# Forget-gate bias in the FoX attention logits: operand layout, handoff between engines, and order of the accumulating matmuls

A Trainium2 kernel in raw Bass, reviewed for correctness before it was run.

## The reference

~~~python
import jax, jax.numpy as jnp
from jax import lax
import numpy as np
D_MODEL = 1024
BATCH = 1
SEQ = 512
DEPTH = 2
CHUNK = 64
Q_BLOCK = 128
MLA_HEADS = 8
MLA_NOPE = 64
MLA_ROPE = 32
MLA_V = 64
Q_LORA = 384
KV_LORA = 256
ROPE_THETA = 10000.0
FOX_HEADS = 8
FOX_HEAD_DIM = 64
CONV_CHANNELS = 512
CONV_WIDTH = 31
FFN_HIDDEN = -(-8 * D_MODEL // (3 * 256)) * 256
N_BRANCHES = 3
RMS_EPS = 1e-6
LN_EPS = 1e-5
IN_SIZES = (
    Q_LORA,
    KV_LORA,
    MLA_ROPE,
    FOX_HEADS * FOX_HEAD_DIM,
    FOX_HEADS * FOX_HEAD_DIM,
    FOX_HEADS * FOX_HEAD_DIM,
    FOX_HEADS,
    2 * CONV_CHANNELS,
    N_BRANCHES * D_MODEL,
)
IN_WIDTH = int(sum(IN_SIZES))
IN_SPLITS = [int(v) for v in np.cumsum(IN_SIZES)[:-1]]
kernel_name = "hybrid_mla_fox_conformer_gated"
def rmsnorm(x, g):
    xf = x.astype(jnp.float32)
    y = xf * lax.rsqrt(jnp.mean(xf * xf, axis=-1, keepdims=True) + RMS_EPS)
    return (y * g.astype(jnp.float32)).astype(x.dtype)
def layernorm(x, g, b):
    xf = x.astype(jnp.float32)
    mu = jnp.mean(xf, axis=-1, keepdims=True)
    var = jnp.mean(jnp.square(xf - mu), axis=-1, keepdims=True)
    y = (xf - mu) * lax.rsqrt(var + LN_EPS)
    return (y * g.astype(jnp.float32) + b.astype(jnp.float32)).astype(x.dtype)
def apply_rope(x, cos, sin):
    half = x.shape[-1] // 2
    x1 = x[..., :half].astype(jnp.float32)
    x2 = x[..., half:].astype(jnp.float32)
    return jnp.concatenate([x1 * cos - x2 * sin, x2 * cos + x1 * sin], axis=-1).astype(x.dtype)
def block_attention(q, k, v, scale, diag_mask, cum=None):
    S = q.shape[2]
    outs = []
    for q0 in range(0, S, Q_BLOCK):
        q1 = q0 + Q_BLOCK
        s = jnp.einsum('bhqd,bhkd->bhqk', q[:, :, q0:q1], k[:, :, :q1]).astype(jnp.float32) * scale
        if cum is not None:
            s = s + cum[:, :, q0:q1, None] - cum[:, :, None, :q1]
        mask = jnp.concatenate([jnp.ones((Q_BLOCK, q0), dtype=bool), diag_mask], axis=1)
        s = jnp.where(mask, s, -jnp.inf)
        p = jax.nn.softmax(s, axis=-1).astype(v.dtype)
        outs.append(jnp.einsum('bhqk,bhkd->bhqd', p, v[:, :, :q1]))
    return jnp.concatenate(outs, axis=2)
def causal_depthwise_conv(u, w, b):
    y = lax.conv_general_dilated(
        u, w[:, None, :], window_strides=(1,), padding=[(CONV_WIDTH - 1, 0)],
        dimension_numbers=('NWC', 'WIO', 'NWC'), feature_group_count=u.shape[-1])
    return y + b
def setup_inputs(seed: int = 0) -> dict:
    key = jax.random.key(seed)
    ks = jax.random.split(key, 24)
    f32 = jnp.float32
    L = DEPTH
    def nrm(k, shape, fan_in, scale=1.0):
        return jax.random.normal(k, shape, f32) * (scale * fan_in ** -0.5)
    def gain(k, shape):
        return 1.0 + 0.05 * jax.random.normal(k, shape, f32)
    out_scale = (2.0 * DEPTH) ** -0.5
    x = jax.random.normal(ks[0], (BATCH, SEQ, D_MODEL), f32)
    positions = (jax.random.randint(ks[1], (BATCH, 1), 0, 4096, dtype=jnp.int32)
                 + jnp.arange(SEQ, dtype=jnp.int32)[None, :])
    b_forget = (jnp.linspace(1.0, 6.0, FOX_HEADS, dtype=f32)[None, :]
                + 0.1 * jax.random.normal(ks[10], (L, FOX_HEADS), f32))
    return {
        "x": x,
        "positions": positions,
        "norm_mix_g": gain(ks[2], (L, D_MODEL)),
        "w_in": nrm(ks[3], (L, D_MODEL, IN_WIDTH), D_MODEL),
        "b_gate": 0.01 * jax.random.normal(ks[4], (L, N_BRANCHES * D_MODEL), f32),
        "q_norm_g": gain(ks[5], (L, Q_LORA)),
        "w_uq": nrm(ks[6], (L, Q_LORA, MLA_HEADS * (MLA_NOPE + MLA_ROPE)), Q_LORA),
        "kv_norm_g": gain(ks[7], (L, KV_LORA)),
        "w_ukv": nrm(ks[8], (L, KV_LORA, MLA_HEADS * (MLA_NOPE + MLA_V)), KV_LORA),
        "b_forget": b_forget,
        "dw_kernel": nrm(ks[11], (L, CONV_WIDTH, CONV_CHANNELS), CONV_WIDTH),
        "dw_bias": 0.01 * jax.random.normal(ks[12], (L, CONV_CHANNELS), f32),
        "conv_ln_g": gain(ks[13], (L, CONV_CHANNELS)),
        "conv_ln_b": 0.01 * jax.random.normal(ks[14], (L, CONV_CHANNELS), f32),
        "w_bo_a": nrm(ks[15], (L, MLA_HEADS * MLA_V, D_MODEL), MLA_HEADS * MLA_V),
        "w_bo_b": nrm(ks[16], (L, FOX_HEADS * FOX_HEAD_DIM, D_MODEL), FOX_HEADS * FOX_HEAD_DIM),
        "w_bo_c": nrm(ks[17], (L, CONV_CHANNELS, D_MODEL), CONV_CHANNELS),
        "w_out": nrm(ks[18], (L, D_MODEL, D_MODEL), D_MODEL, out_scale),
        "norm_ffn_g": gain(ks[19], (L, D_MODEL)),
        "w_ffn_gate": nrm(ks[20], (L, D_MODEL, FFN_HIDDEN), D_MODEL),
        "w_ffn_up": nrm(ks[21], (L, D_MODEL, FFN_HIDDEN), D_MODEL),
        "w_ffn_down": nrm(ks[22], (L, FFN_HIDDEN, D_MODEL), FFN_HIDDEN, out_scale),
        "final_norm_g": gain(ks[23], (D_MODEL,)),
    }
def reference(x, positions, norm_mix_g, w_in, b_gate, q_norm_g, w_uq, kv_norm_g, w_ukv,
              b_forget, dw_kernel, dw_bias, conv_ln_g, conv_ln_b, w_bo_a, w_bo_b, w_bo_c,
              w_out, norm_ffn_g, w_ffn_gate, w_ffn_up, w_ffn_down, final_norm_g):
    B, S, _ = x.shape
    inv_freq = 1.0 / (ROPE_THETA ** (jnp.arange(0, MLA_ROPE, 2, dtype=jnp.float32) / MLA_ROPE))
    ang = positions.astype(jnp.float32)[..., None] * inv_freq
    cos, sin = jnp.cos(ang), jnp.sin(ang)
    idx = jnp.arange(Q_BLOCK)
    chunk_mask = (idx[:, None] // CHUNK) >= (idx[None, :] // CHUNK)
    frame_mask = idx[:, None] >= idx[None, :]
    mla_scale = (MLA_NOPE + MLA_ROPE) ** -0.5
    fox_scale = FOX_HEAD_DIM ** -0.5
    for l in range(DEPTH):
        h = rmsnorm(x, norm_mix_g[l])
        proj = jnp.einsum('bsd,dn->bsn', h, w_in[l])
        (c_q, c_kv, k_r, q_b, k_b, v_b, f_logit, conv_in, gate_logit) = jnp.split(proj, IN_SPLITS, axis=-1)
        q_a = (rmsnorm(c_q, q_norm_g[l]) @ w_uq[l]).reshape(B, S, MLA_HEADS, MLA_NOPE + MLA_ROPE)
        q_rope = apply_rope(q_a[..., MLA_NOPE:], cos[:, :, None, :], sin[:, :, None, :])
        kv = (rmsnorm(c_kv, kv_norm_g[l]) @ w_ukv[l]).reshape(B, S, MLA_HEADS, MLA_NOPE + MLA_V)
        k_rope = apply_rope(k_r, cos, sin)
        k_rope = jnp.broadcast_to(k_rope[:, :, None, :], (B, S, MLA_HEADS, MLA_ROPE))
        qa = jnp.concatenate([q_a[..., :MLA_NOPE], q_rope], axis=-1).transpose(0, 2, 1, 3)
        ka = jnp.concatenate([kv[..., :MLA_NOPE], k_rope], axis=-1).transpose(0, 2, 1, 3)
        va = kv[..., MLA_NOPE:].transpose(0, 2, 1, 3)
        o_a = block_attention(qa, ka, va, mla_scale, chunk_mask)
        o_a = o_a.transpose(0, 2, 1, 3).reshape(B, S, MLA_HEADS * MLA_V) @ w_bo_a[l]
        log_f = jax.nn.log_sigmoid(f_logit.astype(jnp.float32) + b_forget[l].astype(jnp.float32))
        cum = jnp.cumsum(log_f, axis=1).transpose(0, 2, 1)
        qf = q_b.reshape(B, S, FOX_HEADS, FOX_HEAD_DIM).transpose(0, 2, 1, 3)
        kf = k_b.reshape(B, S, FOX_HEADS, FOX_HEAD_DIM).transpose(0, 2, 1, 3)
        vf = v_b.reshape(B, S, FOX_HEADS, FOX_HEAD_DIM).transpose(0, 2, 1, 3)
        o_b = block_attention(qf, kf, vf, fox_scale, frame_mask, cum)
        o_b = o_b.transpose(0, 2, 1, 3).reshape(B, S, FOX_HEADS * FOX_HEAD_DIM) @ w_bo_b[l]
        u = conv_in[..., :CONV_CHANNELS] * jax.nn.sigmoid(conv_in[..., CONV_CHANNELS:])
        u = causal_depthwise_conv(u, dw_kernel[l], dw_bias[l])
        u = jax.nn.silu(layernorm(u, conv_ln_g[l], conv_ln_b[l]))
        o_c = u @ w_bo_c[l]
        g = jax.nn.sigmoid(gate_logit + b_gate[l])
        g_a, g_b, g_c = jnp.split(g, N_BRANCHES, axis=-1)
        y = g_a * o_a + g_b * o_b + g_c * o_c
        x = x + y @ w_out[l]
        h = rmsnorm(x, norm_ffn_g[l])
        ff = jax.nn.silu(h @ w_ffn_gate[l]) * (h @ w_ffn_up[l])
        x = x + ff @ w_ffn_down[l]
    return rmsnorm(x, final_norm_g)
_drawn_inputs = setup_inputs
def setup_inputs(seed=0):
    import zlib
    import numpy as np
    out = dict(_drawn_inputs(seed))
    spreads = {}
    factors = {'norm_mix_g': 3.176,
     'b_gate': 8.0,
     'q_norm_g': 8.0,
     'kv_norm_g': 8.0,
     'dw_bias': 8.0,
     'conv_ln_g': 3.938,
     'conv_ln_b': 8.0}
    for name, (base, spread) in spreads.items():
        noise = np.random.default_rng([zlib.crc32(name.encode()), seed]).standard_normal(out[name].shape)
        drawn = base * np.exp(spread * noise) if base else spread * noise
        out[name] = __import__('jax').numpy.asarray(drawn.astype(out[name].dtype))
    for name, factor in factors.items():
        out[name] = (out[name] * factor).astype(out[name].dtype)
    return out
~~~

## The kernel before

This version passed the check below.

Parts that the change does not touch are left out, as marked.

~~~python
from contextlib import ExitStack, contextmanager
import numpy as np
import concourse.bass as bass
from concourse import mybir
F32 = mybir.dt.float32
F32R = mybir.dt.float32r
BF16 = mybir.dt.bfloat16
I32 = mybir.dt.int32
ALU = mybir.AluOpType
ACT = mybir.ActivationFunctionType
AX_X = mybir.AxisListType.X
P = 128
DEPTH, D, T = 2, 1024, 512
DT = D // P
TT = T // P
Q_LORA, KV_LORA = 384, 256
NOPE, ROPE, VDIM, HEADS = 64, 32, 64, 8
PAIRS = HEADS // 2
CONV, TAPS = 512, 31
CT = CONV // P
FFN = 2816
FT = FFN // P
THETA = 10000.0
RMS_EPS, LN_EPS = 1e-6, 1e-5
MLA_SCALE = (NOPE + ROPE) ** -0.5
FOX_SCALE = NOPE ** -0.5
CHUNK_MASK = 64
MASKED = -1e30
C_Q = 0
C_KV = C_Q + Q_LORA
C_KR = C_KV + KV_LORA
C_QB = C_KR + ROPE
C_KB = C_QB + HEADS * NOPE
C_VB = C_KB + HEADS * NOPE
C_F = C_VB + HEADS * NOPE
C_CONV = C_F + HEADS
C_GATE = C_CONV + 2 * CONV
IN_WIDTH = C_GATE + 3 * D
PARAMS = (("norm_mix_g", 8), ("norm_ffn_g", 8), ("b_gate", 24), ("q_norm_g", 3), ("kv_norm_g", 2), ("dw_bias", 4),
          ("conv_ln_g", 4), ("conv_ln_b", 4))
R_MIX, R_FFN, R_BG, R_Q, R_KV, R_DWB, R_LNG, R_LNB = (sum(n for _, n in PARAMS[:i]) for i in range(8))
ROWS = sum(n for _, n in PARAMS)
G_ROWS = [DEPTH * sum(n for _, n in PARAMS[:i]) + (DT if i else 0) for i in range(8)]
PARAM_ROWS = DEPTH * ROWS + DT
MISC = ROPE + HEADS
CONV_CH, LAT_CH, UP_CH, QKV_CH, MERGE_CH, OUT_CH, FFN_CH, DOWN_CH = 8, 8, 8, 12, 48, 8, 44, 24
CHUNKS = CONV_CH + LAT_CH + UP_CH + QKV_CH + MERGE_CH + OUT_CH + FFN_CH + DOWN_CH
FRONT = 6
FAST = (FT - FRONT) // 2
PRODUCTS = 7
FAST_LOOPS = 2
SPLITS = CHUNKS + 2 * FRONT + PRODUCTS * FAST - FFN_CH
TILES = 8 + 6 + 14 + 12 + 48 + 8 + 2 * FRONT + 8
EVENTS = 8 + 8 + 15 + 12 + 48 + 8 + 2 * FRONT + PRODUCTS * FAST + 24
EVACS = TILES - 10
UP_COPIES = 10
BANKS = 4
SCORE_BANKS = 3
STEPS = 2 * HEADS * TT
RAW, SPLIT = 4, 2
DOWN_K = (6, 8, 8)
DOWN_AT = (0, 6, 14)
RAW_CREDIT, EVAC_CREDIT, EXP_CREDIT, TURN_CREDIT, O_CREDIT, STD_CREDIT = RAW, BANKS, SCORE_BANKS, 2, 1, 1
PART_CREDIT, HALF_CREDIT = 10, 3
CONV_TAPS = (0, 0, 1, 1, 2, 2, 1, 0)
UP_TAPS = (0, 0, 1, 1, 0, 3, 1, 1)
LN_TURNS = 3
PASS2_TURNS = D // P // 2
CENTRE = ((), (0, 1), (2, 3), ())
SWISH = ((), (0, 1), (2, 3), ())
OC_LOW = ((), (0,), (1, 2), (3,))
FEED = ("v0", "q0", "k0", "v1", "q1", "k1", "v2", "q2", "k2", "v3", "q3", "k3", "g0", "g1", "g2", "g3", "g4", "g5")
FEED_STEPS = (4, 3, 3, 4, 3, 4, 3, 4, 3, 3, 4, 3, 4, 3, 4, 3, 4, 3)
FEED_END = [sum(FEED_STEPS[:n + 1]) - 1 for n in range(len(FEED))]
FEED_UNITS = [u for n in FEED_STEPS for u in {3: (3, 3, 2), 4: (2, 2, 2, 2)}[n]] + [3, 3]
GATES_AHEAD = 3
V_TURN_STEPS = {12: 0, 20: 1, 28: 2, 36: 3}
PASS1 = [(3, c) for c in range(4)] + [(j, c) for j in range(GATES_AHEAD) for c in (2, 3)] + [(j, c) for j in range(4, 8) for c in range(4)]
PASS1_TAPS = [3, 3, 2, 2] + [1] * 5 + [2, 5, 3, 1, 0]
STEP_TAPS = [1 + (g % 3 == 1) for g in range(62)] + [1, 1]
TAP_LIST = [(0, k) for k in range(sum(CONV_TAPS) + sum(UP_TAPS))]
TAP_LIST += [(c, k) for k in range(TAPS) for c in (1, 2, 3, 0) if (c, k) not in TAP_LIST]
STEP_TAPS[61] += CT * TAPS - sum(CONV_TAPS) - sum(UP_TAPS) - sum(PASS1_TAPS) - sum(STEP_TAPS)
assert min(STEP_TAPS) >= 0 and sum(FEED_UNITS) == 8 * len(FEED) + 6 and FEED_END[-1] == 61
P_AT = (0, P, 3 * P, 6 * P)
FOX_ORDER = ((0, 0, 0), (1, 0, P), (0, 3, 2 * P), (1, 3, 6 * P), (0, 1, 10 * P), (1, 1, 0), (0, 2, 2 * P), (1, 2, 5 * P))
CUM_ROWS = 32 + HEADS
CUM_HI = ROPE
P_T_STEP = 3 * P
P_T_SIZE = 3 * P_T_STEP + T
CHUNK_LIST = (
    [(1024, None, 1, 1)] * 2 + [(512, None, 1, 1)] * 2 + [(1024, None, 1, 1)] * 2 + [(4 * MISC, None, 1, 2)] * 2
    + [(1024, None, 1, 1)] * 8
    + [(384, None, 1, 3)] * 2 + [(768, None, 2, 3)] * 2 + [(512, None, 2, 2)] * 2 + [(512, None, 1, 1), (512, None, TT, 1)]
    + [(1024, None, 1, 1)] * 12
    + [(1024, None, 1, 1)] * (2 * GATES_AHEAD) + [(1024 if c < 2 else 512, None, 1, 1) for _, c in PASS1]
    + [(1024, None, 1, 1), (512, None, 1, 1)] * 8
    + [(1024, None, 1, 1)] * 8
    + [(1024, None, 1, 1)] * 44
# ... lines 100 to 102 left out
RING_COUNTS = [16 * sum(c[3] for c in CHUNK_LIST[i::RAW]) for i in range(RAW)]
SQUARES, FEEDS = 5 + CT + 2 * DT, 5 + CT + DT + DT + FT + DT
LAT_AT = {2: (0, 1), 3: (2,), 4: (3, 4)}
LAST = (len(PASS1) + 16 + 8 + 2 * FRONT + 8) % BANKS
SUMS = (LAST + 1) % BANKS
UP_TILES = (1, 1, 2, 2, 2, 2, 0, TT)
UP_EVENTS = (1, 1, 2, 2, 2, 2, 1, TT)
HALVES = [(i + ROPE // 2) % ROPE for i in range(ROPE)]
MISC_AT = [16 * sum(c[3] for c in CHUNK_LIST[i % RAW:i + 1:RAW]) for i in (6, 7)]
LAT, CONVS, UP, QKV, MERGE, MERGE2, OUT, FF, DOWN = 0, 8, 16, 24, 36, 68, 84, 92, 136
F_HOME = FT - DOWN_K[0]
W_SLOT = (0, 1, 2, 0, 1, 2, 3)
RAW_G2, RAW_G1, RAW_U1, RAW_U2 = 0, 1, 2, 3
LO_G2, LO_U2, LO_S3, LO_S4, LO_U1, LO_S1, LO_S2 = 4, 5, 6, 7, 1, 2, 3
FAST_AT = FF + 2 * FRONT
SUM_BASE = 4 * FAST
HALF_ORDER = ("t0", "t1", "t2", "t3", "b11", "b21", "b22")
LATE = ()
T_LOWS = {8: (0, 1), 9: (2, 3)}
H_NORM_AT, T_SUMS_AT = 4, 6
HALF_AT = {name: n + 1 for n, name in enumerate(HALF_ORDER)}
HALVES_MADE = len(HALF_ORDER)
RAW_FAST = [16 * sum(c[3] for c in CHUNK_LIST[s:FAST_AT + s + 1:RAW]) for s in range(RAW)]
HALF = T // 2
LAST_CH = len(DOWN_K)
X_BLOCKS = 4
WARM = (8, 4)
X_TILES = DT // X_BLOCKS
X_COPIES = (4, 5, 3, 2, 6, 7)
X_EARLY = 2
OWN = 1 + 1 + 4 + 2 + STEPS + DT + 1 + 1
TWO_PI = 2 * np.pi
ROUND = 1.5 * 2.0 ** 23
PI_PARTS = (6.28125, 4058 / 2.0 ** 21, 3.0199160e-7)
PI_DOWN = 3.1415925
# ... lines 138 to 173 left out
def trunk(nc, dram, out):
    KB = 1024
# ... lines 176 to 216 left out
    exp_sink = sb("exp_sink", [P, 1])
    b_l = sb("b_l", [P, 1])
    eps_t = sb("eps_t", [P, 3])
    neg_max = sb("neg_max", [P, 4])
    row_sum = sb("row_sum", [P, 4])
    row_inv = sb("row_inv", [P, 4])
    std_col = sb("std_col", [P, TT])
    rstd_col = sb("rstd_col", [P, TT])
    cum_x = sb("cum_x", [P, T], F32R)
    r0 = free[0]
    free[0] += 91 * KB
    assert free[0] <= nc.sbuf_usable_end, free[0] - nc.sbuf_usable_end
    head_col = sb("head_col", [P, PAIRS])
    q_t = at("q_t", r0, [P, HEADS, T])
    k_t = at("k_t", r0 + 16 * KB, [P, HEADS, T])
    v_n = at("v_n", r0 + 32 * KB, [P, TT, HEADS * VDIM])
    oa_hi = at("oa_hi", r0 + 40 * KB, [P, PAIRS, T], F32R)
    oa_lo = at("oa_lo", r0 + 48 * KB, [P, PAIRS, T], F32R)
    ob_hi = at("ob_hi", r0 + 56 * KB, [P, PAIRS, T], F32R)
    ob_lo = at("ob_lo", r0 + 64 * KB, [P, PAIRS, T], F32R)
    p_b = at("p_b", r0 + 85 * KB, [P, 12 * P])
    p_t = [at(f"p_t{e}", r0 + 72 * KB + 4 * e * P_T_SIZE, [P, TT * P_T_STEP + 3 * P]) for e in range(2)]
    o_raw = at("o_raw", tmp_off + 4 * KB, [P, T])
    c_hi = at("c_hi", r0 + 40 * KB, [P, 5, T], F32R)
    c_lo = at("c_lo", r0 + 50 * KB, [P, 5, T], F32R)
    rstd_q = at("rstd_q", r0 + 60 * KB, [P, T])
    rstd_kv = at("rstd_kv", r0 + 62 * KB, [P, T])
    lat_sq = [at(f"lat_sq{i}", r0 + (64 + 2 * i) * KB, [P, T]) for i in range(2)]
    lat_acc = at("lat_acc", r0 + 68 * KB, [P, T])
    lat_std = at("lat_std", r0 + 70 * KB, [P, T])
    kv_std = at("kv_std", c_off + 2 * KB, [P, T])
    c_raw = at("c_raw", r0 + 72 * KB, [P, 5, T])
    rope_t = at("rope_t", r0 + 72 * KB, [P, 4, T])
    misc_t = at("misc_t", r0 + 82 * KB, [P, T])
    misc_b = at("misc_b", r0 + 88 * KB, [P, T])
    f_sum = at("f_sum", r0 + 66 * KB, [P, T])
    head_of = at("head_of", tmp_off + 6 * KB, [P, PAIRS, P], F32R)
    key_a = at("key_a", r0 + 84 * KB, [P, T])
    key_b = at("key_b", r0 + 86 * KB, [P, T])
    x_sq = [at(f"x_sq{i}", c_off + 2 * i * KB, [P, T]) for i in range(2)]
    x_acc = at("x_acc", c_off + 4 * KB, [P, T])
    x_std = at("x_std", c_off + 6 * KB, [P, T])
    row_sq = at("row_sq", r0 + 40 * KB, [P, TT, D])
    x_diag = x_acc
    kv_acc = at("kv_acc", c_off, [P, T])
    ln_sq = [at(f"ln_sq{i}", r0 + 2 * i * KB, [P, T]) for i in range(2)]
    ln_acc = at("ln_acc", r0 + 89 * KB, [P, T])
    ln_std = at("ln_std", r0 + 6 * KB, [P, T])
    ln_rstd = ln_acc
# ... lines 266 to 300 left out
    with ExitStack() as ctx:
        bank = [ctx.enter_context(nc.psum_tensor(f"bank{i}", [P, 512], F32)) for i in range(8)]
# ... lines 303 to 305 left out
        def sem(name):
            return ctx.enter_context(nc.semaphore(name))
# ... lines 308 to 324 left out
        stat_done = sem("stat_done")
        std_ready = sem("std_ready")
        rstd_ready = sem("rstd_ready")
        sig_done = sem("sig_done")
        act_own = sem("act_own")
        dve_own = sem("dve_own")
        forget_z = sem("forget_z")
        forget_l = sem("forget_l")
        cum_ready = sem("cum_ready")
        cum_zero = sem("cum_zero")
        cum_hi = sem("cum_hi")
        cum_low = sem("cum_low")
        cum_put = sem("cum_put")
        kr_ready = sem("kr_ready")
        misc_half = sem("misc_half")
        misc_ready = sem("misc_ready")
        kr_put = sem("kr_put")
        vt_done = sem("vt_done")
        v_ready = sem("v_ready")
        mask_zero = sem("mask_zero")
        mask_put = sem("mask_put")
        score_done = sem("score_done")
        max_ready = sem("max_ready")
        exp_done = sem("exp_done")
        norm_done = sem("norm_done")
# ... lines 350 to 405 left out
        def _(sp):
# ... lines 407 to 430 left out
            for l in layers([(freed, SPLITS), (summed, SUM_BASE)]):
# ... lines 432 to 439 left out
                if l == 0:
# ... lines 441 to 445 left out
                    sp.dma_start(dw_rows[0:DEPTH * TAPS, :], dram["dw_kernel"]).then_inc(in_dw, 16)
                    sp.dma_start(pos_i[:], dram["positions"].broadcast_to([P, T])).then_inc(in_pos, 16)
                    with nc.allow_non_contiguous_dma("16 biases"):
                        sp.dma_start(b_f[ROPE:MISC, :], dram["b_forget"].rearrange("l h -> h l")).then_inc(in_bf, 16)
# ... lines 450 to 520 left out
        def _(pool):
# ... lines 522 to 524 left out
            def clear(acc):
                nc.gpsimd.memset(acc[:], 0.0).then_inc(acc_zero, 1)
                pool.wait_ge(acc_zero, zero.add())
            def first_square():
# ... lines 529 to 531 left out
            def add_square(acc, ring, i):
                pool.wait_ge(sq_ready, sq.add())
                nc.gpsimd.tensor_tensor(acc[:], acc[:], ring[i % 2][:], ALU.add).then_inc(sq_added, 1)
                pool.wait_ge(sq_added, sq.value)
            def pair_low(pair):
                hi_out, lo_out = (oa_hi, ob_hi)[pair // PAIRS], (oa_lo, ob_lo)[pair // PAIRS]
                pool.wait_ge(o_hi_done, ohi.add())
# ... lines 539 to 542 left out
            for s, credit in ((lo_done, RAW_CREDIT), (evac_done, EVAC_CREDIT), (exp_done, EXP_CREDIT), (part_out, PART_CREDIT), (half_out, HALF_CREDIT),
                              (turn_out, TURN_CREDIT), (o_hi_done, O_CREDIT), (o_lo_done, O_CREDIT), (std_ready, STD_CREDIT),
                              (sq_ready, DT), (sq_added, DT)):
                pool.sem_inc(s, credit)
            nc.gpsimd.memset(ones[:], 1.0).then_inc(zero_ok, 1)
            nc.gpsimd.memset(eps_t[:, 0:1], RMS_EPS).then_inc(zero_ok, 1)
            nc.gpsimd.memset(eps_t[:, 1:2], LN_EPS).then_inc(zero_ok, 1)
            nc.gpsimd.memset(eps_t[:, 2:3], RMS_EPS / MLA_SCALE ** 2).then_inc(zero_ok, 1)
            nc.gpsimd.memset(u_pad[:, :, 0:TAPS - 1], 0.0).then_inc(zero_ok, 1)
            for l in layers([(sq, SQUARES), (zero, 2), (stat, 6), (pv, HEADS),
                                      (evac, EVACS), (fed, FEEDS), (ohi, HEADS), (ol, HEADS), (own, 2), (fz, 1), (rt, 2)]):
                pool.wait_ge(stat_done, stat.add())
                passed(pool)
                if l:
                    nc.gpsimd.memset(u_pad[:, :, 0:TAPS - 1], 0.0).then_inc(zero_ok, 1)
                first_square()
                for j in range(1, 3):
# ... lines 560 to 563 left out
                F = slice(ROPE, MISC)
                evac.add(6)
                pool.wait_ge(misc_ready, l + 1)
                passed(pool)
                nc.gpsimd.tensor_scalar(key_a[F, :], misc_t[F, :], b_l[F, :], 0.0, ALU.add, ALU.min).then_inc(forget_m, 1)
                nc.gpsimd.tensor_scalar(misc_t[F, :], misc_t[F, :], b_l[F, :], None, ALU.add).then_inc(pool_own, 1)
                pool.wait_ge(forget_m, fz.add())
                passed(pool)
                nc.gpsimd.tensor_scalar(f_sum[F, :], key_a[F, :], 2.0, None, ALU.mult).then_inc(pool_own, 1)
                pool.wait_ge(pool_own, own.add(2))
                nc.gpsimd.tensor_tensor(f_sum[F, :], f_sum[F, :], misc_t[F, :], ALU.subtract).then_inc(forget_z, 1)
                pool.wait_ge(forget_z, fz.value)
                M = slice(NOPE + ROPE, NOPE + ROPE + TT)
                if l == 0:
                    pool.wait_ge(trig, 2)
                    pool.wait_ge(const_ok, 3)
                nc.gpsimd.memset(q_t[M, :, :], 0.0).then_inc(mask_zero, 1)
                nc.gpsimd.memset(k_t[M, :, :], 0.0).then_inc(mask_zero, 1)
                pool.wait_ge(mask_zero, 2 * (l + 1))
                half = ones[M, 0:CHUNK_MASK].unsqueeze(1).broadcast_to([TT, HEADS, CHUNK_MASK])
                for b in range(TT):
                    mine = ident[M, NOPE + ROPE + b:NOPE + ROPE + b + 1]
                    first, second = b * P, b * P + CHUNK_MASK
                    nc.gpsimd.tensor_scalar(q_t[M, :, first:first + CHUNK_MASK], half, mine, None, ALU.mult).then_inc(mask_put, 1)
                    nc.gpsimd.tensor_scalar(k_t[M, :, second:second + CHUNK_MASK], half, mine, MASKED, ALU.mult, ALU.mult).then_inc(mask_put, 1)
                pool.wait_ge(mask_put, 2 * TT * (l + 1))
                if l == 0:
                    nc.gpsimd.tensor_scalar(cum_x[:], ident[:].unsqueeze(1).broadcast_to([P, TT, P]), 0.0, None, ALU.mult).then_inc(cum_zero, 1)
                    pool.wait_ge(cum_zero, 1)
                    nc.gpsimd.memset(head_col[:], 0.0).then_inc(cum_zero, 1)
                    pool.wait_ge(cum_zero, 2)
                    for n in range(4):
                        first = 32 * n + n // 2
                        nc.gpsimd.tensor_copy(head_col[32 * n:32 * n + HEADS, :],
                                              ident[32 * n:32 * n + HEADS, first:first + HEADS:2]).then_inc(cum_zero, 1)
                        pool.wait_ge(cum_zero, 3 + n)
                evac.add(CONV_CH + 2)
                for g in range(HEADS):
                    if g % 4 == 0:
                        pool.wait_ge(rope_turned, rt.add())
                    rows = slice(ROPE * (g % 4), ROPE * (g % 4 + 1))
                    nc.gpsimd.tensor_tensor(q_t[NOPE:NOPE + ROPE, g, :], rope_t[rows, g // 4 * 2, :],
                                            rope_t[rows, g // 4 * 2 + 1, :], ALU.add).then_inc(rope_put, 1)
                evac.add(12)
                for pair in range(2 * PAIRS):
                    if pair:
                        pair_low(pair - 1)
                    if pair == 1:
                        pool.wait_ge(cum_hi, 2 * (l + 1))
                        passed(pool)
                        nc.gpsimd.tensor_tensor(cum_x[32 - CUM_HI:32 - CUM_HI + HEADS, :], f_sum[F, :], cum_x[F, :].bitcast(F32),
                                                ALU.subtract).then_inc(cum_low, 1)
                        pool.wait_ge(cum_low, l + 1)
                pair_low(2 * PAIRS - 1)
                pv.add(HEADS)
                first_square()
                for j in range(1, CT):
                    add_square(ln_acc, ln_sq, j)
                stat.add(2)
                pool.wait_ge(feed_lo, fed.add(5 + CT))
                passed(pool)
                clear(x_acc)
# ... lines 626 to 636 left out
        def _(act):
# ... lines 638 to 651 left out
            def last_split(n):
                i = DOWN + DOWN_CH - LAST_CH + n
                size, dmas = CHUNK_LIST[i][0], CHUNK_LIST[i][3]
                act.wait_ge(raw_ready[i % RAW], rr[i % RAW].add(16 * dmas))
                nc.scalar.copy(last_hi[:, n * 1024:n * 1024 + size], raw[i % RAW][:, 0:size]).then_inc(hi_done, 1)
            def feed(src, gain, hi, sq, i, first=False):
                nc.scalar.activation(hi, src, ACT.Copy, scale=gain).then_inc(feed_hi, 1)
                if not first:
# ... lines 660 to 663 left out
            def root(std, size, eps, scale=1.0):
                act.wait_ge(stat_done, stat.add())
                nc.scalar.activation(std[:], stat_bank[:], ACT.Sqrt, scale=1.0 / (size * scale ** 2),
                                     bias=eps_t[:, eps:eps + 1]).then_inc(std_ready, 1)
            def row_squares(first, last):
                for t in range(first, last):
                    nc.scalar.activation(row_sq[:, t, :], x_rows[:, t, :], ACT.Square, accum_out=row_sum[:, t:t + 1]).then_inc(row_done, 1)
# ... lines 671 to 674 left out
            def first_rstd():
                act.wait_ge(stat_done, stat.add())
                nc.scalar.copy(rstd_x[:], stat_bank[:]).then_inc(std_ready, 1)
            def first_tables():
                act.wait_ge(par_turned, 2)
                nc.scalar.copy(params[:, DEPTH * DT:PARAM_ROWS], o_bank[:, DEPTH * DT:PARAM_ROWS])
                nc.scalar.copy(dwk[:], o_bank[:, P:P + CT * DEPTH * TAPS].rearrange("p (c k) -> p c k", c=CT)).then_inc(par_ok, 1)
            def angle_tables():
                act.wait_ge(angles, 2)
# ... lines 684 to 687 left out
            def attention(l):
                F = slice(ROPE, MISC)
                def turn(g):
# ... lines 691 to 696 left out
                    to = p_t[e][:, q * P:q * P + (q + 1) * P_T_STEP].rearrange("p (k c) -> p k c", c=P_T_STEP)[:, :, 0:P]
                    nc.scalar.copy(to, t_bank[g % 2][:, 0:(q + 1) * P].rearrange("p (k q) -> p k q", q=P)).then_inc(turn_out, 1)
                def pair_out(pair):
                    hi_out = (oa_hi, ob_hi)[pair // PAIRS]
                    act.wait_ge(pv_done, ohi.add())
                    act.wait_ge(o_lo_done, olo.value)
                    olo.add()
                    nc.scalar.copy(o_raw[:], o_bank[:])
                    nc.scalar.copy(hi_out[:, pair % PAIRS, :], o_bank[:]).then_inc(o_hi_done, 1)
                def weights(ended):
                    for n in ended:
                        split(QKV + n + 2)
                        evac.add()
                for g in range(0, STEPS, 2):
# ... lines 711 to 717 left out
                        act.wait_ge(max_ready, mx.add())
                        _, _, q, p_at = step_of(step)
                        w = (q + 1) * P
                        nc.scalar.activation(p_b[:, p_at:p_at + w], s_bank[score_slot(step)][:, 0:w], ACT.Exp,
                                             bias=neg_max[:, step % 4:step % 4 + 1],
                                             accum_out=row_sum[:, step % 4:step % 4 + 1]).then_inc(exp_done, 1)
                    if g < STEPS - 2:
                        weights(ended)
                    if g % 8 == 4 and g > 8:
                        pair_out(g // 8 - 1)
                    if g == 10:
                        act.wait_ge(cum_ready, l + 1)
                        for e in range(2):
                            nc.scalar.copy(cum_x[64 * e + CUM_HI:64 * e + CUM_HI + HEADS, :], f_sum[F, :]).then_inc(cum_hi, 1)
                    if g == 14:
                        nc.scalar.copy(head_of[:], head_col[:].unsqueeze(2).broadcast_to([P, PAIRS, P])).then_inc(cum_put, 1)
                    if g == 18:
                        act.wait_ge(cum_low, l + 1)
                        nc.scalar.copy(cum_x[96 - CUM_HI:96 - CUM_HI + HEADS, :], cum_x[32 - CUM_HI:32 - CUM_HI + HEADS, :].bitcast(F32)).then_inc(cum_put, 1)
                    if g - 4 in V_TURN_STEPS:
                        act.wait_ge(vt_done, vt.add())
                        v = V_TURN_STEPS[g - 4]
                        nc.scalar.copy(v_n[:, :, v * P:(v + 1) * P],
                                       o_bank[:].rearrange("p (t c) -> p t c", t=TT)).then_inc(v_ready, 1)
                turn(STEPS - 4)
                turn(STEPS - 3)
                for n, end in enumerate(FEED_END):
                    if STEPS - 4 <= end < STEPS - 2:
                        split(QKV + n + 2)
                        evac.add()
                turn(STEPS - 2)
# ... lines 749 to 757 left out
            act.wait_ge(par_turned, 1)
            nc.scalar.copy(params[:, 0:DEPTH * DT], s_bank[0][:, 0:DEPTH * DT]).then_inc(par_ok, 1)
            act.wait_ge(par_ok, 1)
            def first_split(c):
                act.wait_ge(raw_ready[c], rr[c].add(16))
                nc.scalar.copy(w_hi[c][:], raw[c][:]).then_inc(hi_done, 1)
            first_split(0)
            for j in range(DT):
                act.wait_ge(x_turned, j + 1)
                nc.scalar.activation(h_hi[:, j, :], x_bank[j][:], ACT.Copy, scale=params[:, j:j + 1]).then_inc(feed_hi, 1)
                if j == 3:
                    for early in range(X_EARLY):
                        act.wait_ge(feed_lo, early + 1)
                        nc.scalar.copy(x_t[:, early, :], x_bank[early][:]).then_inc(x_early, 1)
                if j == 5:
                    first_split(1)
# ... lines 774 to 777 left out
            for l in layers([(ev, EVENTS), (evac, EVACS), (sqa, SQUARES), (stat, 6), (own, 1), (lr, 5), (mt, EVENTS), (olo, HEADS), (vt, PAIRS),
# ... lines 779 to 782 left out
                for c in range(LAT_CH):
# ... lines 784 to 797 left out
                    if c in (0, 1, 3, 4, 5):
                        act.wait_ge(evac_done, evac.add())
                        act.wait_ge(sq_added, sqa.value - 1)
                        sqa.add()
# ... lines 802 to 805 left out
                    if c == 7:
                        nc.scalar.copy(misc_b[0:MISC, :], s_bank[(LAST * l + 5) % BANKS][64:64 + MISC, :]).then_inc(misc_half, 1)
                        root(kv_std, KV_LORA, 0)
                        if l == 0:
                            angle_tables()
                evac.add()
                for c in range(CONV_CH):
                    split(CONVS + c + 2)
                    evac.add()
                    if c % 2 == 0:
                        act.wait_ge(evac_done, evac.value)
                        nc.scalar.activation(tmp[1][:], tmp[0][:], ACT.Sigmoid).then_inc(sig_done, 1)
                    if c == 1:
                        act.wait_ge(forget_z, fl.add())
                        nc.scalar.activation(f_sum[ROPE:MISC, :], f_sum[ROPE:MISC, :], ACT.Exp).then_inc(act_own, 1)
                        act.wait_ge(act_own, own.add())
                        nc.scalar.activation(tmp[3][ROPE:MISC, :], f_sum[ROPE:MISC, :], ACT.Ln, bias=1.0).then_inc(forget_l, 1)
                    for j in LAT_AT.get(c - 1, ()):
                        act.wait_ge(lat_ready, lr.add())
                        nc.scalar.copy(c_hi[:, j, :], c_raw[:, j, :]).then_inc(feed_hi, 1)
                    if 3 <= c < 7:
                        if c == 3:
                            act.wait_ge(kr_ready, kr.add())
                        nc.scalar.copy(k_t[NOPE:NOPE + ROPE, 2 * c - 6:2 * c - 4, :],
                                       key_a[0:ROPE, :].unsqueeze(1).broadcast_to([ROPE, 2, T])).then_inc(kr_put, 1)
                mt.add(LAT_CH + CONV_CH)
                for c in range(UP_CH):
                    for m in range(UP_TILES[c]):
# ... lines 834 to 851 left out
                        else:
                            act.wait_ge(mm_done, mt.add())
                            nc.scalar.copy(v_n[:, m, :], b[:]).then_inc(evac_act, 1)
                    if c == 6:
                        mt.add()
# ... lines 857 to 862 left out
                for m, (j, c) in enumerate(PASS1):
# ... lines 864 to 869 left out
                    if c < 2:
                        act.wait_ge(evac_done, evac.value)
                        nc.scalar.activation(gate[c][:], tmp[c][:], ACT.Sigmoid,
                                             bias=par[:, R_BG + c * DT + j:R_BG + c * DT + j + 1]).then_inc(sig_done, 1)
# ... lines 874 to 890 left out
                    if turn == 2 and c >= 1:
                        for k in SWISH[c]:
                            act.wait_ge(conv_out, co.add())
                            nc.scalar.copy(oc_hi[:, k, :], c_acc[:, k, :]).then_inc(feed_hi, 1)
                def pass2(i, turn=0):
                    for c in range(4):
# ... lines 897 to 899 left out
                        if c % 2 == 0:
                            act.wait_ge(evac_done, evac.value)
                            nc.scalar.activation(gate[e][:], tmp[e][:], ACT.Sigmoid,
                                                 bias=par[:, bass.ds(i * 2 + (R_BG + 2 * DT + e), 1)]).then_inc(sig_done, 1)
                        else:
                            act.wait_ge(y_ready, yr.add())
                            nc.scalar.copy(tile_of(y_hi, i * 2 + e), y_sum[e][:]).then_inc(feed_hi, 1)
                with repeat(act, PASS2_TURNS - 1, [(ev, 4), (evac, 4), (yr, 2), *((r, 16) for r in rr)]) as i:
                    pass2(i)
                pass2(PASS2_TURNS - 1, PASS2_TURNS - 1)
                with repeat(act, 2, [(ev, 4), (evac, 4), (sqa, 4), *((r, 16) for r in rr)]) as i:
                    for c in range(4):
                        split(OUT + c + 2)
                        act.wait_ge(evac_done, evac.add())
                        j = i * 4 + c
                        feed(tile_of(x_t, j), par[:, bass.ds(j + R_FFN, 1)], tile_of(h_hi, j), x_sq, c)
# ... lines 916 to 1048 left out
        def _(dve):
# ... lines 1050 to 1246 left out
            for l in layers([(hi, SPLITS - 2), (mm, EVENTS), (out_n, EVACS), (own, OWN), (taps, CT * TAPS), (sig, 4 + 24 + FRONT),
# ... lines 1248 to 1288 left out
                F = slice(ROPE, MISC)
# ... lines 1290 to 1609 left out
        def _(pe):
# ... lines 1611 to 1614 left out
            part, half = Count(PART_CREDIT), Count(HALF_CREDIT)
            def products(bank_t, rows, slot, cols, m, k_tiles, rhs, k0, first, last, fresh, first_x, half_read=False):
                for k in range(k_tiles):
                    if first_x and k in (2, 4):
# ... lines 1619 to 1628 left out
                return ins
            def chunk(i, rhs, tiles=1, k_tiles=DT, cols=P, k0=0, first=True, last=True, rows=P, fresh=False,
                      bank_free=None, first_x=False, half_read=False):
                pe.wait_ge(lo_done, lo.add())
                for m in range(tiles):
                    if first:
                        if bank_free:
                            bank_free(m)
                        else:
                            pe.wait_ge(evac_done, ev.add())
                        nt[0] += 1
                    products(s_bank[(nt[0] - 1) % BANKS], rows, i % SPLIT, cols, m, k_tiles, rhs, k0, first, last,
                             fresh and m == 0, first_x, half_read).then_inc(mm_done, 1)
            h = lambda k: (h_hi[:, k, :], h_lo[:, k, :])
            def misc_chunk(i, part):
                pe.wait_ge(lo_done, lo.add())
                if part == 0:
                    pe.wait_ge(x_ready, len(X_COPIES))
                    pe.wait_ge(x_early, X_EARLY)
                    pe.wait_ge(evac_done, ev.add())
                    nt[0] += 1
                for k in range(4):
# ... lines 1651 to 1656 left out
            def statistic(src, n_sq):
                pe.wait_ge(sq_added, sqa.add(n_sq))
                pe.wait_ge(std_ready, std.value)
                nc.tensor.matmul(stat_bank[:], ones[:], src[:], start=True, stop=True).then_inc(stat_done, 1)
                std.add()
            def value_chunk(i, k, bank_free):
# ... lines 1663 to 1675 left out
                    ins.then_inc(mm_done, 1)
            def attention(l, rhs):
                fed = ev.value + EVAC_CREDIT
                units = [(n, k) for n in range(len(FEED) + 1) for k in range(DT)]
                def latent_logits(g):
                    _, e, q, _ = step_of(g)
                    head, rows, w = 2 * (g // 8) + e, NOPE + ROPE + TT, (q + 1) * P
                    pe.wait_ge(exp_done, ex.add())
                    nc.tensor.matmul(s_bank[score_slot(g)][:, 0:w], q_t[0:rows, head, q * P:w], k_t[0:rows, head, 0:w],
                                     start=True, stop=True).then_inc(score_done, 1)
                def fox_logits(g):
                    pair, q = g // 8 - PAIRS, step_of(g)[2]
                    if g % 8 == 0:
                        pe.wait_ge(evac_done, fed + FEED.index(f"k{pair}") + 1)
                    if g == STEPS // 2:
                        pe.wait_ge(cum_put, 2 * (l + 1))
                    ex.add()
                    pe.wait_ge(exp_done, ex.add())
                    w = (q + 1) * P
                    b = [s_bank[score_slot(g + e)] for e in range(2)]
                    for e in range(2):
                        rows = slice(NOPE * e, NOPE * (e + 1))
                        nc.tensor.matmul(b[e][:, 0:w], q_t[rows, 2 * pair, q * P:w], k_t[rows, 2 * pair, 0:w], start=True, stop=True)
                    for e in range(2):
                        rows = slice(64 * e, 64 * e + CUM_ROWS)
                        nc.tensor.matmul(b[e][:, 0:w], head_of[rows, pair, :], cum_x[rows, 0:w], start=False, stop=True, skip_group_check=True)
                    for e in range(2):
                        nc.tensor.matmul(b[e][:, q * P:w], ident_b[:], mask_b[:], start=False, stop=True,
                                         skip_group_check=True).then_inc(score_done, 1)
                def logits(g):
                    if g < STEPS // 2:
                        latent_logits(g)
                        latent_logits(g + 1)
                    else:
                        fox_logits(g)
                def unit():
                    n, k = units.pop(0)
                    bank_t = feed_bank[n % 2] if n < len(FEED) else s_bank[0]
                    if k == 0:
                        pe.wait_ge(lo_done, lo.add())
                        if n == 0:
                            pe.wait_ge(std_ready, std.value)
                        if n == len(FEED):
                            pe.wait_ge(exp_done, ex.value + 1)
                        pe.wait_ge(evac_done, fed + max(n - 1, 0))
                        ev.add()
                    w = slice(k * P, (k + 1) * P)
# ... lines 1723 to 1737 left out
                def turn_fox_values(v):
                    pe.wait_ge(evac_done, fed + FEED.index(f"v{v}") + 1)
                    pe.wait_ge(o_hi_done, pairs_in.value)
                    vr.add()
                    for t in range(TT):
                        ins = nc.tensor.transpose(o_bank[:, t * P:(t + 1) * P], tmp[v % 2][:, t * P:(t + 1) * P], ident[:])
                    ins.then_inc(vt_done, 1)
                def values(pair, ago):
                    pe.wait_ge(o_hi_done, pairs_in.value)
                    pairs_in.add()
# ... lines 1748 to 1756 left out
                pe.wait_ge(const_ok, 3)
                pe.wait_ge(evac_done, ev.value + EVAC_CREDIT)
                pe.wait_ge(evac_act, ea.value - 1)
                pe.wait_ge(rope_put, rp.add(HEADS))
# ... lines 1761 to 1792 left out
            def turn_params():
# ... lines 1794 to 1797 left out
                R = DEPTH * TAPS
# ... lines 1799 to 1807 left out
            pe.wait_ge(in_mix, 16)
            nc.tensor.transpose(s_bank[0][:, 0:DEPTH * DT], par_rows[0:DEPTH * DT, :], ident[0:DEPTH * DT, 0:DEPTH * DT]).then_inc(par_turned, 1)
            warm(WARM[1])
            turn_x(0)
            turn_x(1)
            pe.wait_ge(par_ok, 1)
            for l in layers([(lo, SPLITS), (part, 5 * FAST), (half, 3 * FAST), (ev, EVACS), (ea, UP_COPIES), (fl, FEEDS), (sqa, SQUARES), (std, 5), (ex, STEPS),
# ... lines 1815 to 1820 left out
                else:
# ... lines 1822 to 1825 left out
                    pe.wait_ge(x_ready, 3)
                    nc.tensor.matmul(stat_bank[:], ones[:], x_diag[:], start=True, stop=True).then_inc(stat_done, 1)
                    std.add()
                chunk(LAT + 2, h, k_tiles=4, last=False)
# ... lines 1830 to 1843 left out
                def dense_put(n):
                    pe.wait_ge(evac_done, ev.value + n)
                def copied(n):
                    pe.wait_ge(evac_act, ea.value + n)
# ... lines 1848 to 1860 left out
                for m, (j, c) in enumerate(PASS1):
# ... lines 1862 to 1869 left out
                    if (turn, c) == (0, 0):
                        pe.wait_ge(c_summed, (CT - 1) * (l + 1))
                        nc.tensor.matmul(stat_bank[:], ones[:], c_sum[:], start=True, stop=True).then_inc(stat_done, 1)
                    if (turn, c) == (1, 0):
                        statistic(ln_acc, CT)
# ... lines 1875 to 2001 left out
def kernel(**inputs):
# ... lines 2003 to 2026 left out
    for name, a in arrays.items():
        dram[name[3:]] = nc.dram_tensor(name, a.shape, mybir.dt.from_np(a.dtype), kind="ExternalInput").ap()
    out = nc.dram_tensor("out_x", (T, D), F32, kind="ExternalOutput").ap()
# ... lines 2030 to 2033 left out
~~~

## The change

The change adds the cumulative forget-gate bias to the FoX scores without a materialised selector tile. A small `head_col` of shape `[P, HEADS]` holds a one in each head's high row and low row, and one of its columns, broadcast along the free axis, serves as the stationary operand against all of `cum_x`. This drops the duplicate rows 64 to 103, the `head_of` copy, two ScalarE copies per layer and the `cum_put` semaphore. The bias and mask matmuls now come first in each score bank, so that TensorE can run them before the pair's keys have been evacuated.

~~~diff
--- before.py
+++ after.py
@@ -83,9 +83,8 @@
 STEP_TAPS[61] += CT * TAPS - sum(CONV_TAPS) - sum(UP_TAPS) - sum(PASS1_TAPS) - sum(STEP_TAPS)
 assert min(STEP_TAPS) >= 0 and sum(FEED_UNITS) == 8 * len(FEED) + 6 and FEED_END[-1] == 61
 P_AT = (0, P, 3 * P, 6 * P)
 FOX_ORDER = ((0, 0, 0), (1, 0, P), (0, 3, 2 * P), (1, 3, 6 * P), (0, 1, 10 * P), (1, 1, 0), (0, 2, 2 * P), (1, 2, 5 * P))
-CUM_ROWS = 32 + HEADS
 CUM_HI = ROPE
 P_T_STEP = 3 * P
 P_T_SIZE = 3 * P_T_STEP + T
 CHUNK_LIST = (
@@ -225,9 +224,9 @@
     cum_x = sb("cum_x", [P, T], F32R)
     r0 = free[0]
     free[0] += 91 * KB
     assert free[0] <= nc.sbuf_usable_end, free[0] - nc.sbuf_usable_end
-    head_col = sb("head_col", [P, PAIRS])
+    head_col = sb("head_col", [P, HEADS], F32R)
     q_t = at("q_t", r0, [P, HEADS, T])
     k_t = at("k_t", r0 + 16 * KB, [P, HEADS, T])
     v_n = at("v_n", r0 + 32 * KB, [P, TT, HEADS * VDIM])
     oa_hi = at("oa_hi", r0 + 40 * KB, [P, PAIRS, T], F32R)
@@ -249,9 +248,8 @@
     rope_t = at("rope_t", r0 + 72 * KB, [P, 4, T])
     misc_t = at("misc_t", r0 + 82 * KB, [P, T])
     misc_b = at("misc_b", r0 + 88 * KB, [P, T])
     f_sum = at("f_sum", r0 + 66 * KB, [P, T])
-    head_of = at("head_of", tmp_off + 6 * KB, [P, PAIRS, P], F32R)
     key_a = at("key_a", r0 + 84 * KB, [P, T])
     key_b = at("key_b", r0 + 86 * KB, [P, T])
     x_sq = [at(f"x_sq{i}", c_off + 2 * i * KB, [P, T]) for i in range(2)]
     x_acc = at("x_acc", c_off + 4 * KB, [P, T])
@@ -333,9 +331,8 @@
         cum_ready = sem("cum_ready")
         cum_zero = sem("cum_zero")
         cum_hi = sem("cum_hi")
         cum_low = sem("cum_low")
-        cum_put = sem("cum_put")
         kr_ready = sem("kr_ready")
         misc_half = sem("misc_half")
         misc_ready = sem("misc_ready")
         kr_put = sem("kr_put")
@@ -589,14 +586,13 @@
                 pool.wait_ge(mask_put, 2 * TT * (l + 1))
                 if l == 0:
                     nc.gpsimd.tensor_scalar(cum_x[:], ident[:].unsqueeze(1).broadcast_to([P, TT, P]), 0.0, None, ALU.mult).then_inc(cum_zero, 1)
                     pool.wait_ge(cum_zero, 1)
-                    nc.gpsimd.memset(head_col[:], 0.0).then_inc(cum_zero, 1)
+                    nc.gpsimd.tensor_scalar(head_col[:], ident[:, 0:HEADS], 0.0, None, ALU.mult).then_inc(cum_zero, 1)
                     pool.wait_ge(cum_zero, 2)
-                    for n in range(4):
-                        first = 32 * n + n // 2
-                        nc.gpsimd.tensor_copy(head_col[32 * n:32 * n + HEADS, :],
-                                              ident[32 * n:32 * n + HEADS, first:first + HEADS:2]).then_inc(cum_zero, 1)
+                    for n in range(2):
+                        rows = slice(32 * n, 32 * n + HEADS)
+                        nc.gpsimd.tensor_copy(head_col[rows, :], ident[rows, rows]).then_inc(cum_zero, 1)
                         pool.wait_ge(cum_zero, 3 + n)
                 evac.add(CONV_CH + 2)
                 for g in range(HEADS):
                     if g % 4 == 0:
@@ -608,9 +604,9 @@
                 for pair in range(2 * PAIRS):
                     if pair:
                         pair_low(pair - 1)
                     if pair == 1:
-                        pool.wait_ge(cum_hi, 2 * (l + 1))
+                        pool.wait_ge(cum_hi, l + 1)
                         passed(pool)
                         nc.gpsimd.tensor_tensor(cum_x[32 - CUM_HI:32 - CUM_HI + HEADS, :], f_sum[F, :], cum_x[F, :].bitcast(F32),
                                                 ALU.subtract).then_inc(cum_low, 1)
                         pool.wait_ge(cum_low, l + 1)
@@ -726,15 +722,9 @@
                     if g % 8 == 4 and g > 8:
                         pair_out(g // 8 - 1)
                     if g == 10:
                         act.wait_ge(cum_ready, l + 1)
-                        for e in range(2):
-                            nc.scalar.copy(cum_x[64 * e + CUM_HI:64 * e + CUM_HI + HEADS, :], f_sum[F, :]).then_inc(cum_hi, 1)
-                    if g == 14:
-                        nc.scalar.copy(head_of[:], head_col[:].unsqueeze(2).broadcast_to([P, PAIRS, P])).then_inc(cum_put, 1)
-                    if g == 18:
-                        act.wait_ge(cum_low, l + 1)
-                        nc.scalar.copy(cum_x[96 - CUM_HI:96 - CUM_HI + HEADS, :], cum_x[32 - CUM_HI:32 - CUM_HI + HEADS, :].bitcast(F32)).then_inc(cum_put, 1)
+                        nc.scalar.copy(cum_x[CUM_HI:CUM_HI + HEADS, :], f_sum[F, :]).then_inc(cum_hi, 1)
                     if g - 4 in V_TURN_STEPS:
                         act.wait_ge(vt_done, vt.add())
                         v = V_TURN_STEPS[g - 4]
                         nc.scalar.copy(v_n[:, :, v * P:(v + 1) * P],
@@ -1684,24 +1674,25 @@
                     nc.tensor.matmul(s_bank[score_slot(g)][:, 0:w], q_t[0:rows, head, q * P:w], k_t[0:rows, head, 0:w],
                                      start=True, stop=True).then_inc(score_done, 1)
                 def fox_logits(g):
                     pair, q = g // 8 - PAIRS, step_of(g)[2]
-                    if g % 8 == 0:
-                        pe.wait_ge(evac_done, fed + FEED.index(f"k{pair}") + 1)
                     if g == STEPS // 2:
-                        pe.wait_ge(cum_put, 2 * (l + 1))
+                        pe.wait_ge(cum_low, l + 1)
                     ex.add()
                     pe.wait_ge(exp_done, ex.add())
                     w = (q + 1) * P
                     b = [s_bank[score_slot(g + e)] for e in range(2)]
                     for e in range(2):
-                        rows = slice(NOPE * e, NOPE * (e + 1))
-                        nc.tensor.matmul(b[e][:, 0:w], q_t[rows, 2 * pair, q * P:w], k_t[rows, 2 * pair, 0:w], start=True, stop=True)
-                    for e in range(2):
-                        rows = slice(64 * e, 64 * e + CUM_ROWS)
-                        nc.tensor.matmul(b[e][:, 0:w], head_of[rows, pair, :], cum_x[rows, 0:w], start=False, stop=True, skip_group_check=True)
+                        head = head_col[:, 2 * pair + e:2 * pair + e + 1].broadcast_to([P, P])
+                        nc.tensor.matmul(b[e][:, 0:w], head, cum_x[:, 0:w], start=True, stop=True)
                     for e in range(2):
                         nc.tensor.matmul(b[e][:, q * P:w], ident_b[:], mask_b[:], start=False, stop=True,
+                                         skip_group_check=True)
+                    if g % 8 == 0:
+                        pe.wait_ge(evac_done, fed + FEED.index(f"k{pair}") + 1)
+                    for e in range(2):
+                        rows = slice(NOPE * e, NOPE * (e + 1))
+                        nc.tensor.matmul(b[e][:, 0:w], q_t[rows, 2 * pair, q * P:w], k_t[rows, 2 * pair, 0:w], start=False, stop=True,
                                          skip_group_check=True).then_inc(score_done, 1)
                 def logits(g):
                     if g < STEPS // 2:
                         latent_logits(g)
~~~

## The check

The check is the build for the chip, then a run in the instruction-level simulator with its race detector on. The run must end, and the outputs must be finite and agree with the reference within bounds. The ways it can end:

A. it passes
B. a data race: two accesses to the same memory (SBUF, PSUM or DRAM) that nothing orders, a PSUM bank conflict among them
C. a semaphore race: a wait that different increments can meet, or an increment or clear that is not ordered with a wait and can change what the wait sees
D. deadlock or hang: instructions wait on each other for ever, whether the build finds the cycle, the simulator stops, or the run times out
E. NaN or inf turns up in an output or on the way
F. wrong values: finite, but they differ from the reference by more than the check allows
G. a read of memory that was never written or still holds another tile's data, or an access out of bounds
H. the build refuses the kernel: no space, an operand or instruction that the hardware rules do not allow, or a check of the builder such as low-precision accumulation
I. the chip stops the program with an error

## The review, before the run

**Selector and layout.** `CUM_HI` is 32. ScalarE writes the high part to `cum_x[32:40]` and GpSimd writes the low part to `cum_x[0:8]`. `head_col[rows, :]` is copied from `ident[rows, rows]` for rows 0:8 and 32:40, so column h has ones at rows h and 32+h. Head `2 * pair + e` therefore gets high[h] + low[h] on all 128 output rows. This is what the old pair of 40-row matmuls gave.

**Uninitialised reads.** The contraction now covers 128 rows instead of 40. `cum_x[:]` is zeroed over all partitions at `l == 0`, and only rows 0:8 and 32:40 are rewritten. `head_col` is zeroed whole before its two copies. No NaN can enter through the extra rows.

**Semaphore counts.**
- `cum_zero`: 1 and 2 for the zeroing, then 3 and 4 from the two-trip loop, which waits `3 + n`.
- `cum_hi`: one increment per layer against `pool.wait_ge(cum_hi, l + 1)`.
- `cum_low`: one increment per layer; both GpSimd and PE wait for `l + 1`.
- `score_done`: still two per `fox_logits` call, now on the last matmul into each bank. DVE cannot see a partial score.

**Ordering into PE.** The `cum_x[32:40]` write goes ScalarE → `cum_hi` → GpSimd → `cum_low` → PE. The low rows go GpSimd → `cum_low` → PE. GpSimd finished `head_col` under its `cum_zero` waits before issuing the `cum_low` instruction. The old code already relied on a chain through a third engine, by way of `cum_put`.

**Reuse in the second layer.** ScalarE no longer waits on `cum_low`, so its next write of `cum_x[32:40]` needs another order after GpSimd's read. There are two: `cum_low` → PE scores → `score_done` → DVE → `max_ready` → ScalarE, and `o_lo_done` from later `pair_low` calls into `pair_out`. The `f_sum` bytes overlap `ob_lo`, but GpSimd reads them before it writes `ob_lo`, and ScalarE's only copy precedes `cum_hi`.

**Deadlock.** The moved `evac_done` wait now follows the `exp_done` wait. The matmuls issued in between signal nothing, so the set of conditions before the query-key matmul is unchanged. `cum_low` needs `pair_low(0)`, which follows ScalarE's `pair_out(0)` at g = 12. The first FoX step, g = 32, already needs exponentials up to step 30 because the credit is 3. The old `cum_put` condition was stricter, so nothing new can block.

**PSUM.** The `exp_done` wait precedes the first write to either bank. The bias matmul with `start=True` covers `[:, 0:w]` on all 128 partitions and sets those written bits. The mask on `[:, q * P:w]` and the query-key product on `[:, 0:w]` then accumulate on set bits, as the Trainium skill's PSUM page describes. The two heads use different banks, and each bank's `start=True` is its first matmul. The moved wait still precedes the reads of `q_t` and `k_t`.

**Numerics.** The products by one are exact. Adding the query-key product to a bias of several hundred rounds near 3e-5, the same order as before. In masked columns the large negative value swallows the score, which is harmless.

**Build.** Both writers of `head_col` produce F32R, and the same zeroing form was already accepted for `cum_x`. `head_col` grows from 16 to 32 bytes per partition after the space assertion, so little new space is needed. A `[P, 1]` slice broadcast to `[P, P]` gives a stationary operand with column step 0. The skill's TensorE page allows fast weight load for column steps from -1023 to 1024, which includes 0.

**Least trusted place.** The zero-step F32R stationary operand in `head_col[:, 2 * pair + e:2 * pair + e + 1].broadcast_to([P, P])` deserves the least trust, since no visible matmul used one before. Hidden uses of `cum_put`, `head_of` or the old `cum_zero` total of 6 would also break the build or a wait, but no visible line has one.

A 79%, B 4%, C 2%, D 3%, E 1%, F 3%, G 1%, H 6%, I 1%.

Forecast: A

## The result

The version passed the check. It also gave the right result on a Trainium2 chip.

## Which parts matter

Each of these was run through the same check:

- the change without its part at lines 593 to 612 (from `nc.gpsimd.memset(head_col[:], 0.0).then_inc(cum_zero, 1)`) of the kernel before: was refused by the build ("AssertionError: memset: ap has dtype dt.float32r, which MEMSET cannot write (the compiler back end fails NEFF generation with NCC_IXCG864, an ISA check); memset a float32 bitcast of the access pattern instead, ap.bitcast(dt.float32), which fills it with the constant's float32 bits (a float32r matmul truncates the low 12 mantissa bits of whatever the tile holds) /   line 2022, in kernel: trunk(nc, dram, out) /   line 517, in trunk: @block.gpsimd")

## Why

The main risks are the accumulation order in the score banks, the handoff of `cum_x`, the 128-row contraction, and the build rules for a float32r tile.

**PSUM flags.** The bias matmul `nc.tensor.matmul(b[e][:, 0:w], head, cum_x[:, 0:w], start=True, stop=True)` now comes first in each bank. It covers all 128 partitions and every column later used. The mask and the query-key product follow with `start=False`, so both add onto set bits. Had the query-key matmul kept its old `start=True`, it would have cleared the bank's bits and overwritten bias and mask, giving finite wrong scores (not run). `score_done` moved with the last matmul. Left on the mask matmul, it would have released a partial score (not run).

**Rows of the contraction.** The old matmul read 40 rows per head and the new one reads 128. Column h of `head_col` has ones at rows h and 32+h only, and the rest of the tile is zeroed. `cum_x[:]` is zeroed whole at `l == 0`, and only rows 0:8 and 32:40 are written later. The sum is therefore high plus low for one head. An unwritten row would have been a read of memory that was never written, whatever its weight (not run).

**Ordering.** `pe.wait_ge(rope_put, rp.add(HEADS))` comes after GpSimd's `cum_zero` waits in the chain, so it orders the zeroing and `head_col` before any FoX matmul. ScalarE writes the high rows and raises `cum_hi`. GpSimd waits `l + 1`, writes the low rows and raises `cum_low`, on which PE waits for `l + 1`. Both counts rise by one per layer.

For the second layer, `score_done` sits on the last matmul that follows the read of `cum_x`. ScalarE reaches its next `cum_x` write only after further `max_ready` waits.

**Progress.** At g = 10 ScalarE raises `cum_hi`, and at g = 12 it runs `pair_out(0)`, which lets `pair_low(0)` proceed. PE asks for `cum_low` only at g = 32, and there it also needs the exponentials through step 30. ScalarE has issued its part before PE's wait matters. The moved `evac_done` wait still precedes the query-key matmuls, and the matmuls ahead of it raise no semaphore.

**What the part run settles.** Without the GpSimd part the build refuses `memset` on the float32r tile: "MEMSET cannot write". So the plain `memset` had to go once the tile became `F32R`. The change uses `nc.gpsimd.tensor_scalar(head_col[:], ident[:, 0:HEADS], 0.0, None, ALU.mult)`; the message names a `memset` of a float32 bitcast as another way. That part also holds the `cum_hi` wait. Left at `2 * (l + 1)` against one increment per layer, it would have held GpSimd in the first layer, then PE, at g = 32 at the latest, for want of `cum_low`. The refusal came first, so this was not run.

**What stays open.** The pass shows that the zero-step stationary operand is accepted and gives right values. No run isolates it, the new matmul order, the `score_done` move or the `cum_low` wait. The DVE block is largely left out, so the link from `score_done` to `max_ready` is inferred from names and the pass. No timing is shown, so the gain from issuing the bias early is unmeasured.

## On a chip

The result states that this version also gave the right values on a Trainium2 chip, which settles the values of the run that was made. The PSUM page of the Trainium skill says that the chip raises no error when one group's start flag clears another's bits, so there the comparison of values is the only evidence. Nothing shown tells how many chip runs were made.

## The review in hindsight

The forecast was right. The deciding step was the PSUM paragraph: the bias matmul with `start=True` covers `[:, 0:w]`, and the later two accumulate on set bits. The semaphore counts and the g = 12 against g = 32 argument closed the hang.

The build remark "the same zeroing form was already accepted for `cum_x`" was the right check. The run without that part shows that the old `memset` form is refused on a float32r tile.

There is one real flaw, at the least trusted place. The review leaned on the fast-weight-load range, "column steps from -1023 to 1024, which includes 0". That range says when the fast load applies. It does not show that a zero-step float32r stationary operand is legal or reads correctly. The pass settles that point, not the argument. The 6% left on H was a fair price for it.

## What to carry to other kernels

When a tile's dtype becomes float32r, check every instruction that writes it: the build refuses a `memset` there, while a multiply by zero from a finite tile passes here. When matmuls that add up in one bank are reordered, check that no later one has a start flag for the same partitions, that the columns and partitions the others add to have been written since the start, and that the completion increment moves to the new last one. When a contraction is widened, check that every added row of both operands has been written and that its product adds nothing unwanted to the sum. When a producer's increments are cut, recount each wait on that semaphore.
